# A change to a kernel

A Trainium2 kernel in raw Bass. Each change is traced through the code before it is run; then its result is given, and at the end why.

## The inputs

From the reference program:

~~~python
D_MODEL = 1024
BATCH = 1
SEQ = 256
DEPTH = 2
RET_HEADS = 8
RET_DK = 64
RET_DV = D_MODEL // RET_HEADS
RET_CHUNK = 128
RET_ROPE_BASE = 10000.0
ATT_HD = 64
ATT_HEADS = D_MODEL // ATT_HD
ATT_KV_HEADS = 4
WINDOW = 128
ATT_BLOCK = 128
ROPE_DIMS = ATT_HD // 4
ROPE_THETA = 500000.0
PEER_HEADS = 8
PEER_NKEYS = 128
PEER_EXPERTS = PEER_NKEYS * PEER_NKEYS
PEER_QDIM = 256
PEER_TOPK = 16
PEER_CHUNK = 128
EPS = 1e-6
NEG_INF = -1e30
kernel_name = "hybrid_retention_swa_peer_adaln"
_drawn_inputs = setup_inputs
def setup_inputs(seed: int = 0) -> dict:
    key = jax.random.key(seed)
    ks = jax.random.split(key, 18)
    D = D_MODEL
    in_w = 2 * RET_HEADS * RET_DK + 2 * RET_HEADS * RET_DV + ATT_HEADS * ATT_HD + 2 * ATT_KV_HEADS * ATT_HD + 2 * D
    nrm = jax.random.normal
    x = nrm(ks[0], (BATCH, SEQ, D), jnp.float32)
    c = nrm(ks[1], (BATCH, D), jnp.float32)
    positions = (jnp.arange(SEQ, dtype=jnp.int32)[None, :]
                 + jax.random.randint(ks[2], (BATCH, 1), 0, 1024, dtype=jnp.int32))
    ada_w = nrm(ks[3], (DEPTH, D, 6 * D), jnp.float32) * (0.2 * D ** -0.5)
    ada_b = nrm(ks[4], (DEPTH, 6 * D), jnp.float32) * 0.1
    norm1_g = 1.0 + 0.05 * nrm(ks[5], (DEPTH, D), jnp.float32)
    norm2_g = 1.0 + 0.05 * nrm(ks[6], (DEPTH, D), jnp.float32)
    w_in = nrm(ks[7], (DEPTH, D, in_w), jnp.float32) * D ** -0.5
    ret_gn_g = 1.0 + 0.05 * nrm(ks[8], (DEPTH, RET_HEADS * RET_DV), jnp.float32)
    sinks = 0.5 * nrm(ks[9], (DEPTH, ATT_HEADS), jnp.float32)
    w_out = nrm(ks[10], (DEPTH, D, D), jnp.float32) * D ** -0.5
    peer_wq = nrm(ks[11], (DEPTH, D, PEER_HEADS * PEER_QDIM), jnp.float32) * D ** -0.5
    peer_k1 = nrm(ks[12], (DEPTH, PEER_HEADS, PEER_NKEYS, PEER_QDIM // 2), jnp.float32) * (PEER_QDIM // 2) ** -0.5
    peer_k2 = nrm(ks[13], (DEPTH, PEER_HEADS, PEER_NKEYS, PEER_QDIM // 2), jnp.float32) * (PEER_QDIM // 2) ** -0.5
    peer_u = nrm(ks[14], (DEPTH, PEER_EXPERTS, D), jnp.float32) * D ** -0.5
    peer_v = nrm(ks[15], (DEPTH, PEER_EXPERTS, D), jnp.float32) * PEER_HEADS ** -0.5
    final_g = 1.0 + 0.05 * nrm(ks[16], (D,), jnp.float32)
    return {"x": x, "c": c, "positions": positions, "ada_w": ada_w, "ada_b": ada_b,
            "norm1_g": norm1_g, "norm2_g": norm2_g, "w_in": w_in, "ret_gn_g": ret_gn_g,
            "sinks": sinks, "w_out": w_out, "peer_wq": peer_wq, "peer_k1": peer_k1,
            "peer_k2": peer_k2, "peer_u": peer_u, "peer_v": peer_v, "final_g": final_g}
def setup_inputs(seed=0):
    import zlib
    import numpy as np
    out = dict(_drawn_inputs(seed))
    spreads = {}
    factors = {'norm1_g': 5.647, 'norm2_g': 5.557, 'ret_gn_g': 8.0, 'sinks': 32.762}
    for name, (base, spread) in spreads.items():
        noise = np.random.default_rng([zlib.crc32(name.encode()), seed]).standard_normal(out[name].shape)
        drawn = base * np.exp(spread * noise) if base else spread * noise
        out[name] = __import__('jax').numpy.asarray(drawn.astype(out[name].dtype))
    for name, factor in factors.items():
        out[name] = (out[name] * factor).astype(out[name].dtype)
    return out
~~~

## The kernel

This version passes the check below. Parts that the changes do not touch are left out, as marked.

~~~python
from contextlib import ExitStack
import concourse.bass as bass
import concourse.mybir as mybir
import numpy as np
F32 = mybir.dt.float32
F32R = mybir.dt.float32r
F16 = mybir.dt.float16
I32 = mybir.dt.int32
U32 = mybir.dt.uint32
U16 = mybir.dt.uint16
ALU = mybir.AluOpType
ACT = mybir.ActivationFunctionType
AX_X = mybir.AxisListType.X
ds = bass.ds
P = 128
D = 1024
SEQ = 256
DEPTH = 2
EPS = 1e-6
KC = D // P
TB = SEQ // P
RH, RDK, RDV = 8, 64, 128
AH, AKV, AHD = 16, 4, 64
ATT_SCALE = AHD ** -0.5
RSTD_FACTOR = -0.5 / D
LOW_AT = 4
PH, NKEYS, TOPK = 8, 128, 16
UNITS = TB * PH
NARROW = TOPK // 2
N_CAND = TOPK + (TOPK - 1) * NARROW
REMOVED = -3.0e38
C_RQ, C_RK, C_RV, C_AQ, C_AK, C_AV, C_GB, C_GA, C_RG = 0, 4, 8, 16, 24, 26, 28, 36, 44
V_HALF = 512
N_WIN = 52
N_ROT = 9
GA_RAW = 41
N_WOUT, N_WQ, N_U, N_V = KC, 2 * PH, NKEYS, NKEYS
B_WIN = 0
B_WOUT = B_WIN + N_WIN
B_WQ = B_WOUT + N_WOUT
B_U = B_WQ + N_WQ
B_V = B_U + N_U
N_TOKEN = C_AQ - C_RV + C_GB - C_AV
E_WIN = N_WIN - N_TOKEN
E_WQ, E_U, E_ALL = E_WIN, E_WIN + N_WQ, E_WIN + N_WQ + N_U
N_BLOCKS = B_V + N_V
RING = 4
LONG = 16
N_MOD = 6 * KC
SH1, SC1, G1, SH2, SC2, G2 = range(0, N_MOD, KC)
# ... lines 51 to 65 stand in the diff
V_COPIES = 5
SWAPS = 4
BATCH = 8
POOL_TOK, ACT_TOK = 3, 4
GATE_SCALE = 1024.0
N_SPARSE = 40
DENSE = SEQ - N_SPARSE
N_GATE = DENSE // BATCH
N_PICK = PH * TOPK
SP_GROUPS = P // N_SPARSE
SP_STEPS = -(-N_PICK // SP_GROUPS)
SP_PICKS = SP_GROUPS * SP_STEPS
SP_ROWS = SP_GROUPS * N_SPARSE
TAIL = slice(P // 2, P)
SP_SLOTS = 4
SPREAD_AT = 19
TOK_AT = 7
DOT_FIRST, MIX_FIRST, SP_SUM_AT = 2, 61, 120
SP_ACT_AT = 60
N_NARROW = 6
W_PJ = 0
W_DS = W_PJ + N_WIN * SEQ
DW = SEQ + P
W_PT0 = W_DS
W_HF = W_DS + RH * DW
W_SQ = W_HF + KC * SEQ
W_JUNK = W_SQ
W_ROT = W_SQ + 1024
W_DECAY = W_SQ + KC * SEQ
W_S0 = W_DECAY
W_PT1 = W_DECAY
W_TRIG = W_DECAY + RH * DW
W_MASK = W_TRIG + 4 * SEQ
W_VTOK = W_MASK + 2 * P
VW = D + AKV * AHD
W_S1 = W_VTOK + TB * VW
assert W_PT1 + AH * 2 * P == W_MASK and W_S1 + AH * 2 * P <= NKEYS * SEQ
W_QT = 0
W_KT = W_DECAY
W_MOD_WQ = W_KT + 2 * PH * NKEYS
assert W_MOD_WQ + 2 * D <= W_MASK
W_SCORE = 28672
assert NKEYS * DENSE <= W_SCORE
UNIT_BLOCKS = 5
Q_FIRST = 7
N_EARLY = N_WQ - Q_FIRST
N_U1 = UNIT_BLOCKS * UNITS - N_EARLY
TURN_AT = N_U1 + 2
G_FIRST = N_U1 + 5
TOK_COPY_AT = N_U1 - 3
# ... lines 116 to 123 stand in the diff
    return l > 0 and (2 <= m < C_RV or C_AQ <= m < C_AV or C_GB <= m < GA_RAW)
def evicted(m):
    if m >= B_WQ:
        return E_WQ + m - B_WQ
    return m - (C_AQ - C_RV) * (m >= C_AQ) - (C_GB - C_AV) * (m >= C_GB)
def score_heads(j):
    h = 8 * (j // 4) + 4 * (j % 2) + 2 * (j // 2 % 2)
    return h, h + 1
def unit_at(i):
# ... lines 133 to 139 stand in the diff
    return MIX_FIRST + 57 * j // (SP_STEPS - 1)
K_ID, K_ONE, K_IOTA = 0, 128, 256
K_FR, K_FA, K_EPS = 384, 385, 386
K_SEL = 388
K_ALL = K_SEL + N_SPARSE
V_N1, V_N2, V_GN, V_FIN = 0, 16, 32, 48
V_ADAB = 56
V_SINK = V_ADAB + DEPTH * N_MOD
V_C = V_SINK + DEPTH * AH
V_ALL = V_C + KC
TWO_PI_1 = 6.28125
TWO_PI_2 = float(np.float32(2 * np.pi - 6.28125))
TWO_PI_3 = float(np.float32(2 * np.pi - 6.28125 - np.float64(np.float32(2 * np.pi - 6.28125))))
MAGIC = 12582912.0
PI_SAFE = 3.1415925
def ge(eng, sem, value):
    if isinstance(value, int) and value <= 0:
        return
    eng.wait_ge(sem, value)
class Steps:
    def __init__(self, eng, sem):
        self.eng, self.sem, self.n, self.shift = eng, sem, 0, 0
    def done(self, ins):
        ins.then_inc(self.sem, 1)
        self.n += 1
        return self.n + self.shift
    def wait(self, value=None):
        self.eng.wait_ge(self.sem, self.n + self.shift if value is None else value)
    def link(self, ins):
        self.done(ins)
        self.wait()
    def loop(self, count, per, body, first=0):
        start = self.n
        with self.eng.Fori(first, count) as i:
            self.shift = (i - first) * per if per else 0
            body(i)
            assert self.n - start == per, (self.n - start, per)
        self.n, self.shift = start + (count - first) * per, 0
def build(nc, x, c, positions, consts, decay, mask, vectors, ada, win, wout, wq, keys, u, v, u_rows, out):
    ctx = ExitStack()
    with ctx:
        def sb(name, shape, dt=F32):
            return ctx.enter_context(nc.sbuf_tensor(name, shape, dt))
        def sem(name):
            return ctx.enter_context(nc.semaphore(name))
        big = sb("big", [P, NKEYS * SEQ])
        xT = sb("xT", [P, KC, SEQ])
# ... lines 187 to 209 left out
        neg = sb("neg", [P, N_GATE, ACT_TOK])
# ... lines 211 to 269 left out
        hi_ready, lo_ready, block_done, out_taken = map(sem, ("hi_ready", "lo_ready", "block_done", "out_taken"))
# ... lines 271 to 302 left out
        ones_ready, score_used, producted = map(sem, ("ones_ready", "score_used", "producted"))
# ... lines 304 to 311 left out
        EV = E_ALL
        bank = lambda b: ps[:, b, :]
        E, M, Y = (0, 1), (2, 3), (4, 5, 6, 7)
        YC = (1, 0, 2, 3, 4, 5, 6, 7)
        def home(m):
            return (M if m < 2 or C_AQ <= m < C_AQ + 2 else E)[m % 2]
        block = ctx.enter_context(nc.Block())
        @block.sync
        def _(sp):
# ... lines 321 to 331 left out
            def swap(l, g):
                c, half = (2 * g, RDK // 2) if g < 4 else (C_AQ + 2 * (g - 4), AHD // 8)
                ge(sp, rotated, N_ROT * l + g - 1)
                sp.wait_ge(out_taken, l * EV + evicted(c + 1) + 1)
                for at in (0, half, RDK, RDK + half):
                    to = at + half if at % RDK == 0 else at - half
                    sp.dma_start(rot_tmp[to:to + half, g % 2], pj[at:at + half, c:c + 2, :]).then_inc(swap_in[g % 2], 16)
# ... lines 339 to 348 left out
            sp.dma_start(turned_at[:, 0, :].bitcast(I32), positions.partition_broadcast(P)).then_inc(pos_in, 16)
            for a in range(2):
                half = slice(a * KC // 2, (a + 1) * KC // 2)
                sp.dma_start(xT[:, half, :], x[:, half, :]).then_inc(x_in[a], 16)
            sp.dma_start(vec[:], vectors).then_inc(vec_in, 16)
            for which in range(2):
                mods_first(0, which)
            win_first(0)
            mods_first(3, 1)
            win_first(1)
            for which in range(2):
                mods_first(1, which)
            win_first(2)
            win_first(3)
            for which in range(2):
                mods_first(2, which)
            win_first(4)
            win_first(5)
            mods_first(3, 0)
            for j in (6, 7):
                win_first(j)
            srcs = [(N_WIN, lambda l, m: win[l, m]), (N_WOUT, lambda l, m: wout[l, m]),
                    (N_WQ, lambda l, m: wq[l, m]), (N_U, lambda l, m: u[l, m]), (N_V, lambda l, m: v[l, m])]
            for l in range(DEPTH):
                base = l * N_BLOCKS
                for q, (count, src) in enumerate(srcs):
                    first = 0
                    def mods_behind(n):
                        for k in range(2, MOD_WIN[l]):
                            if n == MOD_AT[l][k - 2] + 5:
                                mod_load(MOD_L[l] + k, MOD_AT[l][k] >= B_WQ + Q_FIRST)
                    if q == 0:
                        if l:
                            for j in range(RING):
                                load(src, 0, j, base, l)
                            sp.wait_ge(block_done, l * N_BLOCKS)
                            sp.wait_ge(row_used, 2 * SP_STEPS * l)
                            for a in range(2):
                                mod_load(MOD_L[l] + a)
                            sp.wait_ge(trig_out, 16)
                            sp.dma_start(words(W_TRIG, 4 * SEQ), trig_dram).then_inc(trig_in, 16)
                        for m in range(RING if l else KC, N_WIN):
                            if m == (RING if l else KC + 2):
                                sp.dma_start(words(W_DECAY, RH * DW), decay).then_inc(tables_in, 16)
                                sp.dma_start(mask_t, mask).then_inc(tables_in, 16)
                                if l == 0:
                                    for a in range(2):
# ... lines 396 to 402 stand in the diff
                                if m == (SWAP_BEHIND[l][g] if g < 4 else C_AQ + 2 * (g - 4) + 5):
                                    swap(l, g)
                        first = N_WIN // RING
                    if q == 1:
                        for k in range(N_WOUT):
                            load(src, k // RING, k % RING, base, l)
                            mods_behind(B_WOUT + k)
                        first = N_WOUT // RING
                    if q == 2:
                        for m in range(N_WQ):
                            load(src, m // RING, m % RING, base, l)
                            mods_behind(B_WQ + m)
                        first = N_WQ // RING
                    def mods_beside(at):
                        for k in range(len(MOD_V_AT[l])):
                            if at == (MOD_V_AT[l][k - 2] + 5 if k > 1 else 4 * SPREAD_AT):
                                mod_load_v(MOD_L[l] + MOD_WIN[l] + k)
                    if q == 4:
                        for m in range(N_V):
                            load(src, m // RING, m % RING, base, l)
                            mods_beside(N_U + m)
                        first = N_V // RING
                    if q == 3:
                        with sp.Fori(first, SPREAD_AT) as i:
                            for j in range(RING):
                                load(src, i, j, base, l)
                        sp.wait_ge(tok_copied, 2 * (l + 1))
                        for g in range(SP_GROUPS):
                            sp.dma_start(h_tok[N_SPARSE * g:N_SPARSE * (g + 1), :], h_own[P - N_SPARSE:P, :]).then_inc(tok_spread, 16)
                        sp.wait_ge(spread_clear, 1)
                        sp.wait_ge(picks_ready, l + 1)
                        for g in range(SP_GROUPS):
                            sp.dma_start(spread[N_SPARSE * g:N_SPARSE * (g + 1)],
                                         picked[P - N_SPARSE:P, :, SP_STEPS * g:SP_STEPS * (g + 1)]).then_inc(picks_spread, 16)
                        for m in range(RING * SPREAD_AT, N_U):
                            load(src, m // RING, m % RING, base, l)
                            mods_beside(m)
                        first = N_U // RING
                    if first < count // RING:
                        with sp.Fori(first, count // RING) as i:
                            for j in range(RING):
                                load(src, i, j, base, l)
                    if q == 1:
                        sp.wait_ge(att_out, TB * (l + 1))
                        sp.dma_start(words(W_KT, 2 * PH * NKEYS), keys[l]).then_inc(keys_in, 16)
                    base += count
            for k in range(0, KC, 2):
# ... lines 450 to 453 left out
        def _(pool):
# ... lines 455 to 458 left out
            for l in range(DEPTH):
# ... lines 460 to 464 left out
                def hot(b):
                    if b >= 2:
                        pool.wait_ge(gate_mat, N_GATE * l + b - 1)
# ... lines 468 to 472 left out
                for b in range(N_GATE):
                    hot(b)
                pool.wait_ge(picks_spread, 16 * SP_GROUPS * (l + 1))
                pool.wait_ge(gate_mat, N_GATE * (l + 1))
# ... lines 477 to 486 left out
        def _(act):
# ... lines 488 to 492 left out
            def take(n, dst, func, m):
                act.wait_ge(block_done, n + 1)
                nc.scalar.activation(dst, bank(home(m))[:, 0:SEQ], func).then_inc(out_taken, 1)
# ... lines 496 to 512 left out
            def root(q):
                act.wait_ge(ssq_ready, q + 1)
                nc.scalar.activation(rs[:, 0, :], bank(E[1])[:, 0:SEQ], ACT.Abs_reciprocal_sqrt, bias=eps,
# ... lines 516 to 536 left out
            def take_eight(n, dst):
                act.wait_ge(block_done, n + KC)
                for a in range(KC // 2):
                    nc.scalar.copy(dst[:, 2 * a:2 * a + 2, :], bank(4 + a).rearrange("p (a t) -> p a t", a=2)).then_inc(out_taken, 2)
            for l in range(DEPTH):
                norm(2 * l, SH1, l * N_BLOCKS)
                def copy_v(f):
                    act.wait_ge(block_done, l * N_BLOCKS + C_RV + 4 * (f + 1))
                    for t in range(TB):
                        nc.scalar.copy(vtok[:, t, V_HALF * f:V_HALF * (f + 1)], bank((M, E)[f][t])).then_inc(v_copied, 1)
# ... lines 547 to 602 left out
                for m in range(N_WIN):
# ... lines 604 to 614 left out
                    elif not (C_RV <= m < C_AQ or C_AV <= m < C_GB):
                        if wide(l, m - 1):
                            act.wait_ge(out_taken, l * EV + evicted(m))
                        take(n, pj[:, m:m + 1, :], func, m)
                    if l == 0 and m == ANGLE_AT + 3:
# ... lines 620 to 647 left out
                    if m in (41, 42):
                        gb = pj[:, C_GB + 4 * (m - 41):C_GB + 4 * (m - 40), :]
                        act.wait_ge(out_taken, l * EV + evicted(GA_RAW))
# ... lines 651 to 670 left out
                        nc.scalar.copy(score[:, unit:unit + 2, :],
                                       bank(M[g % 2]).rearrange("p (a n) -> p a n", a=2)).then_inc(score_copied, 1)
                for m in range(N_WQ):
                    n = l * N_BLOCKS + B_WQ + m
                    round_hi(n + 2, (m + 2) % RING)
                    take(n, qt[:, m:m + 1, :], ACT.Copy, m)
                    if m in (6, 10, 14):
                        copy_scores((m - 6) // 4)
                def fill(g):
                    lo, hi = M_PROD + 4 * g, min(M_PROD + 4 * g + 4, N_U)
                    nc.scalar.copy(acts[:, lo:hi, :].rearrange("p m (h t) -> p (m h) t", h=2),
                                   ones[:, 0:DENSE // 2].unsqueeze(1).broadcast_to([P, 2 * (hi - lo), DENSE // 2])
                                   ).then_inc(ones_ready, 1)
                def hot(b):
                    if b >= 2:
                        act.wait_ge(gate_mat, N_GATE * l + b - 1)
                    for t in range(ACT_TOK):
                        o = hot2[:, b % 2, POOL_TOK + t, :]
                        col = b * BATCH + POOL_TOK + t
                        nc.scalar.activation(o, iota, ACT.Square, bias=rt[:, 1, col:col + 1], scale=-1.0).then_inc(act_step, 1)
                        st.n += 1
                    st.wait()
                    for t in range(ACT_TOK):
                        o = hot2[:, b % 2, POOL_TOK + t, :]
                        col = b * BATCH + POOL_TOK + t
                        last = nc.scalar.activation(o, o, ACT.Relu, bias=rt[:, 2, col:col + 1],
                                                    scale=neg[:, b, t:t + 1])
                    last.then_inc(hot2_act, 1)
                def round_pair(m, s):
                    nc.scalar.copy(pair_hi[s][:, 0:2, 0:nd], acts[:, ds(m, 2), 0:nd]).then_inc(phi_ready, 1)
                nd = DENSE
                n_fill = (N_PROD + 3) // 4
                nc.scalar.activation(small[:, 0, 3, 0:1], eps, ACT.Gelu)
                for m in range(N_U):
                    n = l * N_BLOCKS + B_U + m
                    for b in range(N_GATE):
                        if gate_after(b) - 1 == m:
                            if b == 0:
                                act.wait_ge(choices_ready, 2 * (l + 1))
                            hot(b)
                    if m == N_U - 1:
                        act.wait_ge(gate_used, N_GATE * (l + 1))
                        round_pair(0, 0)
                    round_hi(n + 2, (n + 2) % RING)
                    act.wait_ge(block_done, n + 1)
                    if m in WIDE_U:
                        nc.scalar.copy(p_both[:, 1, m % 2, 0:nd], bank(EU[m % 4])[:, nd:2 * nd]).then_inc(ulow_copied, 1)
# ... lines 718 to 724 stand in the diff
                        o = acts[:, m:m + 1, 0:nd]
                    else:
                        if m >= M_PROD + 2 and m not in LATE_U:
# ... lines 728 to 734 stand in the diff
                        half = m - TOK_COPY_AT
                        if half == 0:
                            act.wait_ge(tok_turned, l + 1)
                            act.wait_ge(score_used, l + 1)
                        nc.scalar.copy(h_own[TAIL, 512 * half:512 * (half + 1)], bank(M[half])[TAIL]).then_inc(tok_copied, 1)
                    if 8 <= m < 8 + 4 * n_fill and m % 4 == 0:
                        fill((m - 8) // 4)
                    if m == N_U1 - 1:
                        act.wait_ge(shifted, l + 1)
                        nc.scalar.activation(res[:, 2, :, :], res[:, 2, :, :], ACT.Exp).then_inc(exped, 1)
                def outputs(i, end=False):
                    for j in range(RING):
                        m = RING * i + j
                        n = l * N_BLOCKS + B_V + m
                        if j % 2 == 0 and not (end and j):
                            act.wait_ge(block_done, n)
                            round_pair(m + 2, 1 - j // 2)
                        if not (end and (j == 3 or j == 2 and l == DEPTH - 1)):
                            round_hi(n + 2, (j + 2) % RING)
                act.wait_ge(producted, (l + 1) * N_PROD)
                st.loop(SP_ACT_AT // RING, 0, outputs)
                act.wait_ge(row_used, 2 * SP_STEPS * l + SP_STEPS)
                nc.scalar.activation(dots, dots, ACT.Gelu).then_inc(sp_gelu, 1)
                st.loop(N_V // RING - 1, 0, outputs, first=SP_ACT_AT // RING)
                root_table()
                outputs(N_V // RING - 1, end=True)
            squares(2 * DEPTH)
            root(2 * DEPTH)
        @block.vector
        def _(dve):
            st = Steps(dve, vec_step)
            us = Steps(dve, unit_step)
            tt, ts, stt = nc.vector.tensor_tensor, nc.vector.tensor_scalar, nc.vector.scalar_tensor_tensor
            def low(n, j):
                dve.wait_ge(hi_ready, n + 1)
                tt(w_lo[:, j % 2, :], raw[:, j, :], w_hi[:, j % 2, :].bitcast(F32), ALU.subtract).then_inc(lo_ready, 1)
            mod_all = mod[:].rearrange("p l n -> p (l n)")
            def mod_block(n, row):
                s = n % 2
                nc.vector.tensor_tensor_reduce(row, row, cond[:], 1.0, 0.0, ALU.mult, ALU.add,
                                               mod_sum[:, s:s + 1]).then_inc(mod_used, 1)
                if s:
                    dve.wait_ge(mod_used, n + 1)
                    st.link(tt(mod_all[:, n - 1:n + 1], mod_sum[:, 0:2], vec[:, V_ADAB + n - 1:V_ADAB + n + 1], ALU.add))
            def angle(a, half):
                cosw, sinw, ang, turns = (tw[a][:, i, :] for i in range(4))
# ... lines 781 to 814 left out
            def rstd_chain(q):
                ssq = bank(E[1])[:, 0:SEQ]
# ... lines 817 to 870 left out
            for l in range(DEPTH):
# ... lines 872 to 935 left out
                def merge(g):
# ... lines 937 to 939 left out
                    dve.wait_ge(out_taken, l * EV + evicted(C_RG + 2 * g + 1) + 1)
# ... lines 941 to 951 left out
                def mod_at(m):
                    if m in MOD_AT[l]:
                        k = MOD_AT[l].index(m)
                        dve.wait_ge(mod_in1[k % 2], 16 * (MOD_WIN[0] // 2 * l + k // 2 + 1))
                        mod_block(MOD_L[l] + k, (mod_ring_wq if m >= B_WQ + Q_FIRST else mod_ring1)[:, k % 2, :])
                def add_wide(m):
                    at = [j for j in range(N_WIN) if wide(l, j)].index(m)
                    dve.wait_ge(wide_copied, at + 1)
                    tt(pj[:, m, :], pj[:, m, :], bank(home(m))[:, 0:SEQ], ALU.add).then_inc(out_taken, 1)
                for m in range(N_WIN):
# ... lines 962 to 966 left out
                    if l == 0 and m in (ANGLE_AT, ANGLE_AT + 1):
                        angle(1, m - ANGLE_AT)
# ... lines 969 to 1078 left out
                nd = DENSE
# ... lines 1080 to 1088 left out
                def hot(b):
                    if b >= 2:
                        dve.wait_ge(gate_mat, N_GATE * l + b - 1)
# ... lines 1092 to 1101 left out
                def weigh(b, products):
                    if b == 0:
                        dve.wait_ge(ones_ready, (l + 1) * ((N_PROD + 3) // 4))
                        dve.wait_ge(out_taken, l * EV + E_U + M_PROD)
                    else:
                        dve.wait_ge(gate_used, N_GATE * l + b)
                    dve.wait_ge(gate_mat, N_GATE * l + b + 1)
                    if products:
                        dve.wait_ge(producted, l * N_PROD + products)
# ... lines 1111 to 1113 left out
                def product(m, weighed):
                    dve.wait_ge(out_taken, l * EV + E_U + m + 1)
                    if weighed:
                        dve.wait_ge(gate_used, N_GATE * l + weighed)
                    tt(acts[:, m, 0:nd], acts[:, m, 0:nd], acted[:, m % 2, 0:nd], ALU.mult).then_inc(producted, 1)
                def low_pair(m):
                    s = m // 2 % 2
                    dve.wait_ge(phi_ready, (l * N_V + m) // 2 + 1)
                    tt(pair_lo[s][:, 0:2, 0:nd], acts[:, m:m + 2, 0:nd], pair_hi[s][:, 0:2, 0:nd].bitcast(F32), ALU.subtract
# ... lines 1123 to 1151 left out
                def mod_beside(at):
                    if at in MOD_V_AT[l]:
                        k = MOD_V_AT[l].index(at)
                        dve.wait_ge(mod_in2[k % 2], 16 * (len(MOD_V_AT[0]) // 2 * l + k // 2 + 1))
                        mod_block(MOD_L[l] + MOD_WIN[l] + k, mod_ring2[:, k % 2, :])
                weighed = products = 0
                for m in range(N_U):
                    low(n0 + m + 1, (n0 + m + 1) % RING)
                    mod_beside(m)
                    if m < N_U1:
                        unit((m + N_EARLY) // UNIT_BLOCKS, (m + N_EARLY) % UNIT_BLOCKS)
                    if m == N_U1 - 4:
                        us.wait()
                        nc.vector.tensor_copy(sums[:, 0:1], sums[:, 0:1]).then_inc(score_used, 1)
                    if m == N_U1 - 1:
# ... lines 1167 to 1169 left out
                    if m == N_U1:
# ... lines 1171 to 1185 left out
                    for at in (m - 2, m - 1):
                        if at >= M_PROD and m == (at + 2 if at in LATE_U else at + 1):
                            product(at, weighed)
                            products += 1
                    for b in range(N_GATE):
# ... lines 1191 to 1195 left out
                assert weighed == N_GATE
                low_pair(0)
                product(N_U - 1, weighed)
                dve.wait_ge(producted, (l + 1) * N_PROD)
                n0 = l * N_BLOCKS + B_V
                def add_low(p):
                    dve.wait_ge(block_done, n0 + N_V - N_NARROW + p)
                    for k in (2 * p - 2, 2 * p - 1):
                        stt(xT[:, k, :], bank(YC[k])[:, nd:nd + SEQ], mod[:, l, G2 + k:G2 + k + 1], xT[:, k, :],
                            ALU.mult, ALU.add).then_inc(y_low, 1)
                def outputs(i, end=False):
                    for j in range(RING):
# ... lines 1208 to 1216 left out
                        mod_beside(N_U + RING * i + j)
# ... lines 1218 to 1232 left out
                for k in range(KC):
# ... lines 1234 to 1237 left out
                    to = xT[:, k, 0:nd]
                    stt(to, bank(YC[k])[:, 0:nd], mod[:, l, G2 + k:G2 + k + 1], to, ALU.mult, ALU.add).then_inc(x_ready, 1)
# ... lines 1240 to 1245 left out
        def _(pe):
            mm, turn = nc.tensor.matmul, nc.tensor.transpose
            def project(n, e, j, both=False, nd=SEQ, behind=2, to=None, then=None):
                s = j % 2
                pe.wait_ge(hi_ready, n + 1)
                if e is not None:
                    ge(pe, out_taken, e - behind + 1)
                full = bank(E[s] if to is None else to)
                o = full[:, 0:nd]
                for k in range(KC):
# ... lines 1256 to 1259 left out
                    else:
                        mm(o, w, h_hi[:, k, 0:nd], start=(k == 0), stop=False)
                        mm(o, w, h_lo[:, k, 0:nd], start=False, stop=False)
                pe.wait_ge(lo_ready, n + 1)
                for k in range(KC):
                    last = mm(o, w_lo[:, s, P * k:P * (k + 1)], h_hi[:, k, 0:nd], start=False, stop=(k == KC - 1),
# ... lines 1266 to 1296 left out
            def project_pair(q, n, e):
# ... lines 1298 to 1301 left out
                    return mm(o[s], w_hi[:, s, P * k:P * (k + 1)], h_lo[:, k, :], start=False, stop=(k == KC - 1))
                def low_with_hi(s, k):
                    mm(o[s], w_lo[:, s, P * k:P * (k + 1)], h_hi[:, k, :], start=False, stop=False)
                pe.wait_ge(hi_ready, n + 2)
                ge(pe, out_taken, e)
                pe.wait_ge(lo_ready, n + 1)
                for k in range(KC):
                    pe.wait_ge(hhi_ready, KC * q + k + 1)
                    for s in range(2):
                        with_hi(s, k)
                    low_with_hi(0, k)
                    if k:
                        pe.wait_ge(h_ready, KC * q + k)
                        for s in range(2):
                            with_lo(s, k - 1)
                pe.wait_ge(h_ready, KC * (q + 1))
                with_lo(0, KC - 1).then_inc(block_done, 1)
                pe.wait_ge(lo_ready, n + 2)
                for k in range(KC):
                    low_with_hi(1, k)
                with_lo(1, KC - 1).then_inc(block_done, 1)
            def add_half(j):
                return mm(bank(EU[j % 4])[:, 0:DENSE], ident_r, p_both[:, 1, j % 2, 0:DENSE], start=False, stop=True,
                          skip_group_check=True)
            def project_wide(l, m, j, after_wide=True, first=FIRST_U[0], halves=0):
                s, n = j % 2, l * N_BLOCKS + B_U + m
                pe.wait_ge(hi_ready, n + 1)
                pe.wait_ge(out_taken, l * EV + E_U + m - 2)
                o = bank(EU[j % 4])
                for k in range(KC):
                    mm(o[:, 0:2 * DENSE].rearrange("p (a t) -> p a t", a=2), w_hi[:, s, P * k:P * (k + 1)], h_both[:, :, k, 0:DENSE],
                       start=(k == 0), stop=False, skip_group_check=True)
                pe.wait_ge(lo_ready, n + 1)
                for k in range(KC):
                    last = mm(o[:, 0:DENSE], w_lo[:, s, P * k:P * (k + 1)], h_hi[:, k, 0:DENSE], start=False, stop=False,
                              skip_group_check=True)
                if after_wide:
                    pe.wait_ge(ulow_copied, l * len(WIDE_U) + halves + m - first)
                    last = add_half(j - 1)
                last.then_inc(block_done, 1)
            def stage_wide(l):
                with pe.Fori(0, (N_U1 - TOK_AT) // LONG) as i:
                    for j in range(LONG):
                        project_wide(l, TOK_AT + LONG * i + j, TOK_AT + j)
            def square_sum(q, k):
                pe.wait_ge(sq_ready, KC * q + k + 1)
                last = mm(bank(E[1])[:, 0:SEQ], ones, sq[:, k, :], start=(k == 0), stop=(k == KC - 1))
# ... lines 1349 to 1355 stand in the diff
            pe.wait_ge(small_in, 16)
            for k in range(KC):
                square_sum(0, k)
            first_scales(PE_GROUP)
            for l in range(DEPTH):
                if l:
                    project_pair(2 * l, l * N_BLOCKS, l * EV)
                else:
                    project_eight()
                def project_v(m):
                    n = l * N_BLOCKS + m
                    s, f, q = m % 2, (m - C_RV) // 4, (m - C_RV) % 4
                    o = [bank(b) for b in (M, E)[f]]
                    def part(t, c, w, h):
                        return mm(o[t], h[:, 2 * q + c, P * t:P * (t + 1)], w[:, s, V_HALF * c:V_HALF * (c + 1)],
                                  start=(q == 0 and c == 0 and w is w_hi and h is h_hi),
                                  stop=(q == 3 and c == 1 and w is w_lo))
                    pe.wait_ge(hi_ready, n + 1)
                    for t in range(TB):
                        if l and q == 0:
                            pe.wait_ge(out_taken, l * EV + (C_RV - 1 if f else 1) + t)
                        for c in range(2):
                            part(t, c, w_hi, h_hi)
                            part(t, c, w_hi, h_lo)
                    pe.wait_ge(lo_ready, n + 1)
                    for t in range(TB):
                        for c in range(2):
                            last = part(t, c, w_lo, h_hi)
                    last.then_inc(block_done, 1)
                def project_av(m):
                    n = l * N_BLOCKS + m
                    s, r = m % 2, m - C_AV
                    def part(t, c, w, h):
                        return mm(bank(M[1])[:, SEQ * t:SEQ * (t + 1)], h[:, 4 * r + c, P * t:P * (t + 1)],
                                  w[:, s, SEQ * c:SEQ * (c + 1)],
                                  start=(r == 0 and c == 0 and t == 0 and w is w_hi and h is h_hi),
                                  stop=(r == 1 and c == 3 and w is w_lo), skip_group_check=True)
                    pe.wait_ge(hi_ready, n + 1)
                    if r == 0:
                        pe.wait_ge(v_copied, V_COPIES * l + 4)
                    for t in range(TB):
                        for c in range(4):
                            part(t, c, w_hi, h_hi)
                            part(t, c, w_hi, h_lo)
                    pe.wait_ge(lo_ready, n + 1)
                    for t in range(TB):
                        for c in range(4):
# ... lines 1403 to 1478 left out
                for m in range(2 if l else KC, N_WIN):
# ... lines 1480 to 1483 left out
                    else:
                        if C_AQ <= m < C_AQ + 4:
                            pe.wait_ge(v_copied, V_COPIES * l + m - C_AQ + 1)
                        project(l * N_BLOCKS + m, l * EV + evicted(m) if m >= 4 else None, m % RING, wide(l, m), to=home(m))
# ... lines 1488 to 1532 left out
                pe.wait_ge(out_taken, l * EV + E_WIN)
                square_sums(2 * l + 1)
                project_pair(2 * l + 1, l * N_BLOCKS + B_WQ, l * EV + E_WQ)
                def scores(pair):
                    if pair == 0:
                        pe.wait_ge(keys_in, 16 * (l + 1))
                    pe.wait_ge(out_taken, l * EV + E_WQ + 4 * pair + 4)
# ... lines 1540 to 1544 left out
                            last = mm(bank(M[g % 2])[:, P * a:P * (a + 1)], qt[:, 2 * h + side, P * t:P * (t + 1)],
                                      kt[:, 2 * h + side, :], start=True, stop=True)
                        last.then_inc(score_ready, 1)
                for m in range(2, N_WQ):
                    project(l * N_BLOCKS + B_WQ + m, l * EV + E_WQ + m if m >= 4 else None, m % RING)
                    if m in (5, 9, 13):
                        scores((m - 5) // 4)
                for m in range(2):
                    project(l * N_BLOCKS + B_U + m, l * EV + E_U + m, m % RING, nd=DENSE)
                scores(3)
                def turn_tokens():
                    pe.wait_ge(score_copied, 8 * (l + 1))
                    pe.wait_ge(ident_ready, l + 1)
                    for k in range(KC):
                        for h in (h_hi, h_lo):
                            last = mm(bank(M[k // 4])[:, P * (k % 4):P * (k % 4 + 1)], h[:, k, SEQ - P:SEQ], ident_r,
                                      start=(h is h_hi and k % 4 == 0), stop=(h is h_lo and k % 4 == 3), skip_group_check=True)
                    last.then_inc(tok_turned, 1)
                for m in range(2, TOK_AT - 1):
                    project(l * N_BLOCKS + B_U + m, l * EV + E_U + m, m % RING, nd=DENSE)
                project_wide(l, TOK_AT - 1, TOK_AT - 1, after_wide=False)
                turn_tokens()
                stage_wide(l)
                def gate(b):
                    g = N_GATE * l
                    if b >= 2:
                        pe.wait_ge(gate_used, g + b - 1)
                    pe.wait_ge(hot1_ready, g + b + 1)
                    pe.wait_ge(hot2_dve, g + b + 1)
                    pe.wait_ge(hot2_act, g + b + 1)
                    pe.wait_ge(hot2_pool, g + b + 1)
                    for h in range(2):
                        for t in range(BATCH // 2):
                            o = bank(2 + 2 * (b % 2) + h)[:, P * t:P * (t + 1)]
                            k = BATCH // 2 * h + t
                            for c in (1, 0):
                                last = mm(o, hot2h[:, b % 2, k, c, :], hot1h[:, b % 2, k // 2, :, k % 2], start=(c == 1), stop=(c == 0))
                    last.then_inc(gate_mat, 1)
                def last_half():
                    pe.wait_ge(ulow_copied, l * len(WIDE_U) + len(FIRST_U))
                    return add_half(FIRST_U[-1])
                def last_late_half():
                    pe.wait_ge(ulow_copied, (l + 1) * len(WIDE_U))
                    return add_half(LATE_U[-1])
                for m in range(N_U1, N_U):
                    after_first, after_late = m - FIRST_U[-1], m - LATE_U[-1]
                    if m in LATE_U:
# ... lines 1592 to 1598 stand in the diff
                        pe.wait_ge(score_copied, 8 * (l + 1))
                        pe.wait_ge(tok_copied, 2 * (l + 1))
                        for a in range(3):
                            for t in range(TB):
                                o = bank(M[a // 2])[:, SEQ * (a % 2) + P * t:SEQ * (a % 2) + P * (t + 1)]
                                last = turn(o, res[:, a, PH * t:PH * (t + 1), :].rearrange("p a k -> p (a k)"), ident)
                        last.then_inc(choice_turned, 1)
                    for b in range(N_GATE):
# ... lines 1607 to 1612 stand in the diff
                    pp, vv = ((pair_hi, w_hi), (pair_lo, w_hi), (pair_hi, w_lo))[which]
                    return mm(bank(YC[c])[:, 0:nd], vv[:, j % 2, P * c:P * (c + 1)], pp[j // 2][:, j % 2, 0:nd],
                              start=False, stop=False, skip_group_check=True)
                def both_y(j, c, begin):
                    return mm(bank(YC[c])[:, 0:2 * nd].rearrange("p (a t) -> p a t", a=2), w_hi[:, j % 2, P * c:P * (c + 1)],
                              (h_both[:, :, j - 2, 0:nd] if j >= 2 else p_both[:, j, :, 0:nd]), start=begin, stop=False, skip_group_check=True)
                def outputs_y(i, blocks, first=False, last_ones=False):
                    for j in range(blocks):
                        m = RING * i + j
                        n = l * N_BLOCKS + B_V + m
                        begin = first and j == 0
                        pe.wait_ge(hi_ready, n + 1)
                        if j % 2 == 0:
                            pe.wait_ge(plo_ready, l * (N_V // 2) + i * (RING // 2) + j // 2 + 1)
                        p = m - (N_V - N_NARROW) if last_ones else -1
                        if p >= 0:
                            held = (2 * p - 2, 2 * p - 1) if p else ()
                            for which in range(3):
                                if which == 2:
                                    pe.wait_ge(lo_ready, n + 1)
                                for c in range(KC):
                                    if c not in held:
                                        last = part_y(j, c, which)
                            for c in held:
                                pe.wait_ge(y_low, KC * l + c + 1)
                                for which in range(3):
                                    last = part_y(j, c, which)
                        else:
                            for c in (2, 3, 4, 5, 6, 7, 0, 1):
                                if begin and c == 0:
                                    pe.wait_ge(out_taken, l * EV + E_U + N_U)
                                both_y(j, c, begin)
                            pe.wait_ge(lo_ready, n + 1)
                            for c in range(KC):
                                last = part_y(j, c, 2)
                        last.then_inc(block_done, 1)
                def sum_mixed():
                    pe.wait_ge(row_used, 2 * SP_STEPS * (l + 1))
                    for c in range(KC):
                        mm(bank(YC[c])[:, 2 * nd:2 * nd + N_SPARSE], mixed[:, P * c:P * (c + 1)], sel[0:SP_ROWS], start=False, stop=False,
                           skip_group_check=True)
                outputs_y(0, RING, first=True)
                with pe.Fori(1, SP_SUM_AT // RING) as i:
                    outputs_y(i, RING)
                sum_mixed()
                for i in range(SP_SUM_AT // RING, N_V // RING - 1):
                    outputs_y(i, RING, last_ones=True)
# ... lines 1660 to 1750 left out
~~~

## The check

Each version is built for the chip and then run in the instruction-level simulator with its race detector on. The run must end, and the outputs must be finite and agree with the reference within bounds. A version can fail by a data race, a semaphore race, a deadlock, NaN or inf, wrong values, a read of memory that it has not written, or a refusal by the build. The simulator fills memory that was never written with NaN and refuses most reads of bytes that still belong to an earlier tile.

## Change 1, to the kernel above

~~~diff
--- before.py
+++ after.py
@@ -51,15 +51,15 @@
 MOD_FIRST = 2 * KC
 MOD_GROUP = 4
 MOD_WQ = tuple(B_WQ + m for m in (1, 2, 3, 4, 5, 6, 8, 10, 12, 14))
-MOD_AT = ((16, 18, 19, 21, 23, 25, 27, 30, 31, 32, 33, 37, 38, 39, 40, 41, 42, 43, 44, 45, 47, 49, 51, 52, 53, 54) + MOD_WQ,
+MOD_AT = ((16, 18, 19, 21, 23, 25, 27, 28, 30, 31, 32, 33, 37, 38, 39, 40, 41, 42, 43, 44, 45, 47, 49, 51, 52, 53) + MOD_WQ,
           (5, 7, 9, 11, 12, 13, 14, 16, 18, 19, 21, 23, 25, 27, 29, 30, 31, 32, 42, 43, 47, 49, 51, 52) + MOD_WQ[:8])
 ROTATE_AT = ((9, 10, 11, 12), (4, 6, 8, 10))
 SWAP_BEHIND = ((12, 12, 14, 15), (5, 7, 9, 11))
 RET_AT = (14, 10)
-ANGLE_AT = 13
+ANGLE_AT = 8
 PE_GROUP = 3
 MOD_WIN = tuple(len(at) for at in MOD_AT)
-MOD_V_AT = ((86, 92, 98, 104, 110, 116) + tuple(N_U + m for m in (4, 10, 60, 119, 120, 124)), ())
+MOD_V_AT = ((84, 88, 92, 96, 100, 104, 108, 112, 116) + tuple(N_U + m for m in (4, 31, 60)), ())
 MOD_L = (MOD_FIRST, MOD_FIRST + MOD_WIN[0] + len(MOD_V_AT[0]))
 assert MOD_L[1] + MOD_WIN[1] + len(MOD_V_AT[1]) == DEPTH * N_MOD
 assert MOD_L[1] == N_MOD + 2 * KC and not MOD_WIN[0] % 2
@@ -116,8 +116,9 @@
 M_PROD = N_U1 + 6
 N_PROD = N_U - M_PROD
 FIRST_U = range(TOK_AT - 1, N_U1)
-LATE_U = range(81, 123)
+LATE_U = range(77, 123)
 WIDE_U = tuple(FIRST_U) + tuple(LATE_U)
+SEAM_BANK = {N_U1 + 2: 4, N_U1 + 3: 5}
 assert G_FIRST < LATE_U[0] and N_U1 % 4 == 3 and LATE_U[0] % 4 == 1 and (LATE_U[-1] + 1) % 4 == 3
 EU = (1, 6, 7, 0)
 def wide(l, m):
@@ -133,7 +134,7 @@
     pair, half, one = i // 4, i // 2 % 2, i % 2
     return PH * half + 2 * pair + one, 2 * pair + half
 def gate_after(b):
-    return G_FIRST + b * 50 // N_GATE
+    return G_FIRST + b * 49 // N_GATE
 def dot_at(j):
     return DOT_FIRST + 57 * j // (SP_STEPS - 1)
 def mix_at(j):
@@ -396,7 +397,7 @@
                                         mod_load(MOD_FIRST + a)
                             load(src, m // RING, m % RING, base, l)
                             mods_behind(m)
-                            if l == 0 and m == ANGLE_AT + 7:
+                            if l == 0 and m == ANGLE_AT + 12:
                                 sp.wait_ge(trig_made, 2)
                                 sp.dma_start(trig_dram, words(W_TRIG, 4 * SEQ)).then_inc(trig_out, 16)
                             for g in range(N_ROT):
@@ -718,7 +719,8 @@
                     if m - 1 in FIRST_U:
                         nc.scalar.activation(acts[:, m - 1:m, 0:nd], bank(EU[(m - 1) % 4])[:, 0:nd], ACT.Gelu).then_inc(out_taken, 1)
                     if m - 1 in LATE_U:
-                        act.wait_ge(producted, l * N_PROD + m - M_PROD - 2)
+                        if m > M_PROD + 2:
+                            act.wait_ge(producted, l * N_PROD + m - M_PROD - 2)
                         nc.scalar.activation(acted[:, (m - 1) % 2:(m - 1) % 2 + 1, 0:nd], bank(EU[(m - 1) % 4])[:, 0:nd],
                                              ACT.Gelu).then_inc(out_taken, 1)
                     if m < M_PROD:
@@ -728,7 +730,7 @@
                             act.wait_ge(producted, l * N_PROD + m - M_PROD - 1)
                         o = acted[:, m % 2:m % 2 + 1, 0:nd]
                     if m not in WIDE_U:
-                        nc.scalar.activation(o, bank(E[m % 2])[:, 0:nd], ACT.Gelu).then_inc(out_taken, 1)
+                        nc.scalar.activation(o, bank(SEAM_BANK.get(m, E[m % 2]))[:, 0:nd], ACT.Gelu).then_inc(out_taken, 1)
                     if m == 2:
                         copy_scores(3)
                     if m in (TOK_COPY_AT, TOK_COPY_AT + 1):
@@ -1349,7 +1351,7 @@
                 if k == KC - 1:
                     last.then_inc(ssq_ready, 1)
             def square_sums(q):
-                for k in (0, 2, 6, 4, 7):
+                for k in (0, 2, 4, 6, 7):
                     if k < 6:
                         pe.wait_ge(sq_paired, 3 * (q - 1) + k // 2 + 1)
                     square_sum(q, k)
@@ -1592,7 +1594,8 @@
                         project_wide(l, m, m, m > LATE_U[0], LATE_U[0], len(FIRST_U))
                     else:
                         project(l * N_BLOCKS + B_U + m, l * EV + E_U + m, m % RING, nd=DENSE,
-                                behind=3 if after_first in (1, 2) or after_late in (1, 2) else 2,
+                                behind=3 if after_first in (1, 2) or after_late in (1, 2) else 4 if after_first in (3, 4, 5, 6) else 2,
+                                to=SEAM_BANK.get(m),
                                 then=last_half if after_first == 1 else last_late_half if after_late == 1 else None)
                     if m == TURN_AT:
                         pe.wait_ge(gates_ready, l + 1)
@@ -1607,6 +1610,7 @@
                         if gate_after(b) == m:
                             if b == 0:
                                 pe.wait_ge(choices_ready, 2 * (l + 1))
+                                pe.wait_ge(out_taken, l * EV + E_U + N_U1 + 4)
                             gate(b)
                 nd = DENSE
                 def part_y(j, c, which):
~~~

### Trace

**Step 1, the hunks in order.**
- `MOD_AT[0]`, `ANGLE_AT` 13 to 8, `MOD_V_AT[0]`: when DVE reduces modulation rows and makes the attention angles, and when SP loads rows into `mod_ring1` and `mod_ring2`.
- `LATE_U` starts at 77 instead of 81; new `SEAM_BANK` names PSUM banks 4 and 5.
- `gate_after` uses 49 instead of 50.
- SP's trig store test becomes `ANGLE_AT + 12`.
- ACT's late Gelu waits on `producted` only for `m > M_PROD + 2`.
- ACT's plain Gelu reads `SEAM_BANK.get(m, E[m % 2])`.
- `square_sums` visits k in another order.
- PE's plain projections get `behind=4` for some blocks and `to=SEAM_BANK.get(m)`.
- PE waits on `out_taken` before gate 0.

**Step 2, constants.** UNITS = 16 and N_EARLY = 9, so N_U1 = 71, TURN_AT = 73, G_FIRST = 76, M_PROD = 77, N_PROD = 51. FIRST_U is 6..70, LATE_U 77..122, SEAM_BANK {73: 4, 74: 5}, DENSE = 216, N_GATE = 27. The assert needs 76 < 77, 71 % 4 = 3, 77 % 4 = 1 and 123 % 4 = 3; all hold.

`MOD_AT[0]` has 26 + 10 = 36 entries in both versions. `MOD_V_AT[0]` has 9 + 3 = 12, formerly 6 + 6. MOD_L[1] = 16 + 36 + 12 = 64 = 48 + 16, and 36 is even. The asserts hold.

**Step 3, modulation rows.** Can a row be awaited before SP can load it? Row k is loaded at `MOD_AT[l][k - 2] + 5`. For the new entry 28 (k = 7) the load sits at 25 + 5 = 30; row 9 (at 31) loads at 33, whose block slot needs only block 29 rounded and subtracted. DVE at 31 has passed that. Rows 24 and 25 are used at 52 and 53; rows 26 and 27 load at 57 and 58, inside w_out. No row moves later, so consumers in norm 2 see them no later than before.

For the V list, rows 0 and 1 load at 76. Rows 2 to 9 load at 89, 93, ..., 117, row 10 at 121 and row 11 at 137. All lie in 76..255, where `mods_beside` is called with every integer. SP at 89 follows the use at 84; block 89's slot is that of block 85, whose `low` DVE issues at m = 84 just before `mod_beside(84)`. No cycle. Each slot reuse depends on `mod_load_v`, whose body is left out; its order of n is unchanged. Layer 1's first 16 rows now end at 188 instead of 252, before they are used.

**Step 4, angles.** `angle(1, m - ANGLE_AT)` runs on DVE at m = 8 and 9, formerly 13 and 14; ACT's part follows at 11, formerly 16. SP's store test is 8 + 12 = 20, formerly 13 + 7 = 20, still behind `trig_made` of 2. Does ACT at 11 block DVE at 9? DVE at 9 needs rounded blocks that ACT makes two iterations ahead, so no cycle appears.

Could the scratch collide? Rotations at `ROTATE_AT[0]` (9..12) now come among or after the angles instead of before them. The scratch of `tw` and `rot_tmp` is declared in left-out lines. The decay table load at m = 10 already preceded the old angles, so it cannot share bytes that the angles still use unless the old code was wrong as well. This remains an unseen risk, and nothing printed shows an overlap.

**Step 5, PE blocks 71 to 81 and their banks.** `project` waits `out_taken` for m - behind + 1 blocks taken.
- m = 71, behind 3: 69 taken, blocks 0..68. Bank 1, last held by block 68 (EU[0]). Covered. `last_half` adds into bank 7.
- m = 72: 70 taken; bank 0, last held by block 67. Covered.
- m = 73, behind 4: 70 taken; bank 4. No earlier U block and no gate has used it.
- m = 74: 71 taken; bank 5, the same.
- m = 75: 72 taken, blocks 0..71; bank 1 held block 71. Exactly covered.
- m = 76: 73 taken; bank 0 held block 72. Exactly covered.
- m = 77, wide: `E_U + m - 2` = 75 taken; bank 6 held block 69.
- m = 78: 76 taken; bank 7 held block 70.
- m = 79: 77 taken, blocks 0..76; bank 0 held block 76. Covered.
- m = 80: 78 taken; bank 1 held block 75.
- m = 81: 79 taken; bank 6 held block 77. Covered.

Earlier users of banks 4 and 5 are the previous phases' Y outputs; their readers feed x, hence h, which PE awaited through `h_ready` in `project_pair`.

At the far end, m = 123 uses bank 1 with behind 3: 121 taken, and block 120 held it. This is as before.

**Step 6, gates against the seam banks.** `gate(b)` writes banks 2 + 2*(b % 2) + h. Gate 0 takes 2 and 3, gate 1 takes 4 and 5 at m = 77. Gate 1 has no `gate_used` wait, so does PE overwrite block 74 while ACT reads bank 5? The added wait `E_U + N_U1 + 4` is 75 taken, blocks 0..74, before gate 0. That closes it. ACT takes block 74 in its iteration 74, before its `hot(0)` at 75, and needs nothing from gate 0: no deadlock.

The Trainium skill's PSUM page says a first matmul clears the bits of its whole bank on the quadrants written. Gate's four 128-column groups each start and finish in turn, so no open group is lost, and the project group in bank 4 is closed by then.

**Step 7, late blocks on ACT.** Iteration 77: ulow copy from bank 6 after `block_done`; 76 is in neither range. Iteration 78: takes 77 into `acted[1]`; the old formula would give l*51 - 1, skipped by `m > 79`. Iteration 79 takes 78 into `acted[0]`, wait value l*51, skipped. ACT has already passed `producted` of 51 before layer 0's V phase, so the skips are safe. Iteration 80 takes 79 into `acted[1]` and waits l*51 + 1, which is product(77), its last reader. Iteration 123 takes 122 after 45 + l*51 - 1 = l*51 + 44 products, that is through product(120). Then 123 itself goes to `acted[1]`, last held by 121: the plain wait is 123 - 77 - 1 = 45, product(121). Correct.

PE's half adds: at 78 `ulow_copied` of 65 + 78 - 77 = 66, the copy of block 77. At 122 it is 110, and `last_late_half` waits 111 = 65 + 46. The p_both slot m % 2 is rewritten after `block_done` of m, past the add that read it.

**Step 8, DVE products.** Block 77 is multiplied at m = 79, needing 78 taken; ACT does that in iteration 78, which needs PE block 78 and DVE's `low(78)` from m = 77. Block 122 goes at 124 with 123; 126 at 127; 127 after the loop: 51 in all. `product` waits earlier weighs, `weigh` waits earlier products, and multiplication commutes.

Cycle check: ACT's `hot(2)` at 78 waits for gate 0, issued at PE 76. PE's gate 2 at 79 waits weigh 0, which needs 77 taken, given by ACT 76. Consistent.

**Step 9, gate spacing.** 76, 77, 79, 81, 83, 85, 86, ..., last 76 + 1274 // 27 = 123. All distinct and inside the loop. Where DVE places `weigh` is left out, but its assertion counts all 27; earlier gates leave more room.

**Step 10, square sums.** Order 0, 2, 4, 6, 7 still starts at k = 0 and stops at 7. Pair 4 waits for 3*(q - 1) + 3; nothing printed makes that pair depend on square 6. Only rounding order changes.

**Step 11, weighing.** No fault was found. The riskiest new access is gate 1 over banks 4 and 5, closed by `pe.wait_ge(out_taken, l * EV + E_U + N_U1 + 4)`; next is bank 0 at block 76, closed by behind 4. The residue of doubt is the unseen scratch of the earlier angles. The forecast is a pass.

Verdict before the run: it passes the check (chance of passing: 82 in 100).

### Result

The version passed the check. It also gave the right result on a Trainium2 chip.

## Why change 1 passed

A near version was refused by the build:

~~~text
ValueError: Slice must be None, int, slice, DynSlice, or RuntimeValue
  line 1246, in build: @block.tensor
  line 1595, in _: project(l * N_BLOCKS + B_U + m, l * EV + E_U + m, m % RING, nd=DENSE,
  line 1254, in project: full = bank(E[s] if to is None else to)
  line 314, in <lambda>: bank = lambda b: ps[:, b, :]
~~~

From that version to this one:

~~~diff
--- before.py
+++ after.py
@@ -119,5 +119,5 @@
 LATE_U = range(77, 123)
 WIDE_U = tuple(FIRST_U) + tuple(LATE_U)
-SEAM_BANK = {N_U1 + 2: 2, N_U1 + 3: 3}
+SEAM_BANK = {N_U1 + 2: 4, N_U1 + 3: 5}
 assert G_FIRST < LATE_U[0] and N_U1 % 4 == 3 and LATE_U[0] % 4 == 1 and (LATE_U[-1] + 1) % 4 == 3
 EU = (1, 6, 7, 0)
@@ -720,5 +720,6 @@
                         nc.scalar.activation(acts[:, m - 1:m, 0:nd], bank(EU[(m - 1) % 4])[:, 0:nd], ACT.Gelu).then_inc(out_taken, 1)
                     if m - 1 in LATE_U:
-                        act.wait_ge(producted, l * N_PROD + m - M_PROD - 2)
+                        if m > M_PROD + 2:
+                            act.wait_ge(producted, l * N_PROD + m - M_PROD - 2)
                         nc.scalar.activation(acted[:, (m - 1) % 2:(m - 1) % 2 + 1, 0:nd], bank(EU[(m - 1) % 4])[:, 0:nd],
                                              ACT.Gelu).then_inc(out_taken, 1)
@@ -1595,5 +1596,5 @@
                         project(l * N_BLOCKS + B_U + m, l * EV + E_U + m, m % RING, nd=DENSE,
                                 behind=3 if after_first in (1, 2) or after_late in (1, 2) else 4 if after_first in (3, 4, 5, 6) else 2,
-                                to=bank(SEAM_BANK[m]) if m in SEAM_BANK else None,
+                                to=SEAM_BANK.get(m),
                                 then=last_half if after_first == 1 else last_late_half if after_late == 1 else None)
                     if m == TURN_AT:
~~~

The most fragile new access is the plain projection of blocks 73 and 74 into banks 4 and 5. Those banks soon belong to gate 1, since `o = bank(2 + 2 * (b % 2) + h)` gives 4 and 5 for b = 1, and `if b >= 2` skips its `gate_used` wait. The new `pe.wait_ge(out_taken, l * EV + E_U + N_U1 + 4)` asks for 75 taken blocks, 0 to 74, so ACT has read both banks before gate 0, and gate 1 comes later on PE.

The projection must also name its bank in the form that `project` expects. Its line is `full = bank(E[s] if to is None else to)`, so `to` is a bank number. `to=SEAM_BANK.get(m)` gives 4, 5 or None, and None falls back to `E[s]`. ACT reads the same bank through `bank(SEAM_BANK.get(m, E[m % 2]))`.

The near version passed `bank(SEAM_BANK[m])`, already an access pattern. `bank` was then applied twice, and `ps[:, b, :]` refused the pattern as an index. The message names that call, that line of `project` and the lambda. The deciding rule, one `bank` per number, comes from the code; the accepted index types come from the message. The near version's data order was not run.

The trace in hindsight. The forecast was right. Steps 5 and 6 decided it: the bank and `out_taken` counts for blocks 71 to 81, and 75 taken blocks before gate 0, recount correctly. Step 5 is false in "Earlier users of banks 4 and 5 are the previous phases' Y outputs": in layer 0, `take_eight` reads `bank(4 + a)`, so the first eight projections used them too. Step 5 also never checked that `to` is a number passed once through `bank`, the point on which the near version was refused. Step 4's doubt about the scratch of the earlier angles, and step 9's placing of `weigh`, rested on left-out lines; the pass, on the chip too, leaves no sign of a fault there.

To carry over. When a projection is redirected to another PSUM bank, check that the argument has the form the callee indexes with (number or access pattern), and that the bank's next writer waits until the redirected block has been read.
